# A change to a kernel

A Trainium2 kernel in raw Bass. Each change is traced through the code before it is run; then its result is given, and at the end why.

## The inputs

From the reference program:

~~~python
D_MODEL = 1024
BATCH = 1
SEQ = 256
DEPTH = 2
CHUNK = 64
PLE_DIM = 256
EPS = 1e-6
N_EVEN = (DEPTH + 1) // 2
N_ODD = DEPTH // 2
MIX_WIDTH = D_MODEL
A_HEADS = 8
A_HEAD_DIM = MIX_WIDTH // 2 // A_HEADS
A_WIDTH = A_HEADS * A_HEAD_DIM
GMLP_BLOCK = 128
B_WIDTH = MIX_WIDTH - A_WIDTH
CONV_W = 3
AB_IN = 2 * A_WIDTH + 3 * B_WIDTH
C_HEAD_DIM = 128
C_HEADS = D_MODEL // C_HEAD_DIM
C_WIDTH = C_HEADS * C_HEAD_DIM
D_FF = ((8 * D_MODEL // 3 + 127) // 128) * 128
N_EXPERTS = 8
TOP_K = 2
E_FF = 7 * D_MODEL // 2
kernel_name = "hybrid_gmlp_shortconv_hgrn2_moe_trunk"
_drawn_inputs = setup_inputs
def setup_inputs(seed: int = 0) -> dict:
    key = jax.random.key(seed)
    ks = iter(jax.random.split(key, 32))
    f32 = jnp.float32
    def nrm(shape, scale):
        return jax.random.normal(next(ks), shape, f32) * scale
    return {
        "x": nrm((BATCH, SEQ, D_MODEL), 1.0),
        "p": nrm((DEPTH, BATCH, SEQ, PLE_DIM), 1.0),
        "norm_g": 1.0 + nrm((DEPTH, 4, D_MODEL), 0.1),
        "w_in_ab": nrm((N_EVEN, D_MODEL, AB_IN), D_MODEL ** -0.5),
        "a_ln_g": 1.0 + nrm((N_EVEN, A_WIDTH), 0.1),
        "a_ln_b": nrm((N_EVEN, A_WIDTH), 0.1),
        "a_ws": nrm((N_EVEN, A_HEADS, GMLP_BLOCK, GMLP_BLOCK), GMLP_BLOCK ** -0.5),
        "a_bs": 1.0 + nrm((N_EVEN, A_HEADS, GMLP_BLOCK), 0.1),
        "b_conv": nrm((N_EVEN, CONV_W, B_WIDTH), CONV_W ** -0.5),
        "w_out_ab": nrm((N_EVEN, MIX_WIDTH, D_MODEL), MIX_WIDTH ** -0.5),
        "ffn_w_gu": nrm((N_EVEN, D_MODEL, 2 * D_FF), D_MODEL ** -0.5),
        "ffn_w_down": nrm((N_EVEN, D_FF, D_MODEL), D_FF ** -0.5),
        "w_in_c": nrm((N_ODD, D_MODEL, 4 * C_WIDTH), D_MODEL ** -0.5),
        "lb_param": nrm((DEPTH, C_WIDTH), 0.5),
        "c_onorm_g": 1.0 + nrm((N_ODD, C_WIDTH), 0.1),
        "w_out_c": nrm((N_ODD, C_WIDTH, D_MODEL), C_WIDTH ** -0.5),
        "w_router": nrm((N_ODD, D_MODEL, N_EXPERTS), D_MODEL ** -0.5),
        "b_router": nrm((N_ODD, N_EXPERTS), 0.01),
        "e_w_gu": nrm((N_ODD, N_EXPERTS, D_MODEL, 2 * E_FF), D_MODEL ** -0.5),
        "e_w_down": nrm((N_ODD, N_EXPERTS, E_FF, D_MODEL), E_FF ** -0.5),
        "ple_w_proj": nrm((DEPTH, PLE_DIM, D_MODEL), PLE_DIM ** -0.5),
        "ple_w_gate": nrm((DEPTH, D_MODEL, D_MODEL), D_MODEL ** -0.5),
    }
def setup_inputs(seed=0):
    import zlib
    import numpy as np
    out = dict(_drawn_inputs(seed))
    spreads = {}
    factors = {}
    for name, (base, spread) in spreads.items():
        noise = np.random.default_rng([zlib.crc32(name.encode()), seed]).standard_normal(out[name].shape)
        drawn = base * np.exp(spread * noise) if base else spread * noise
        out[name] = __import__('jax').numpy.asarray(drawn.astype(out[name].dtype))
    for name, factor in factors.items():
        out[name] = (out[name] * factor).astype(out[name].dtype)
    return out
~~~

## The kernel

This version passes the check below. Parts that the changes do not touch are left out, as marked.

~~~python
from contextlib import ExitStack
import concourse.bass as bass
from concourse import mybir
ALU = mybir.AluOpType
ACT = mybir.ActivationFunctionType
AXX = mybir.AxisListType.X
F32 = mybir.dt.float32
F32R = mybir.dt.float32r
BF16 = mybir.dt.bfloat16
I32 = mybir.dt.int32
U8 = mybir.dt.uint8
P = 128
# ... lines 13 to 16 left out
N = 512
EPS = 1e-6
V_N00, V_N02, V_N10, V_N12, V_LB0, V_LB1, V_ABS, V_CONV, V_ON, V_COLS = 0, 8, 16, 24, 32, 40, 48, 56, 68, 76
def trunk(nc, x_d, pT_d, columns_d, norm_g, w_in_ab, a_ln_g, a_ln_b, wsT_d, w_out_ab, ffn_w_gu,
          ffn_w_down, w_in_c, c_onorm_g, w_out_c, w_router, b_router, e_w_gu, e_w_down,
          ple_w_proj, ple_w_gate, out_d):
    _, SEQ, D = x_d.shape
    T = SEQ // P
    KT = D // P
    HK = KT // 2
    FF = ffn_w_down.shape[1]
    FB = FF // 256
    E = e_w_down.shape[1]
    EF = e_w_down.shape[2]
    EU = EF // N
    ITEM = 6 * EU
    CAP = 88
    SLOTS = 96
    MAIN = 4 * SLOTS
    XTRA = T * P * 2 // (CAP + 1)
    assert 3 * CAP >= T * P
    ITEMS = E + XTRA
# ... lines 39 to 46 left out
    G_OUTC = G_INC + 16
    G_MOE = G_OUTC + 4
    assert G_MOE % RING == 0 and ITEM % RING == 0 and G_MOE % RAW == 0
    with ExitStack() as ctx:
        def sb(name, shape, dt=F32):
            return ctx.enter_context(nc.sbuf_tensor(name, shape, dt))
        def sem(name):
            return ctx.enter_context(nc.semaphore(name))
# ... lines 55 to 67 left out
        he_last = nc.alloc_sbuf_tensor_at("he_last", [P, MAIN], F32, offset=hT_at)
        he = sb("he", [P, MAIN])
        SC = sb("SC", [P, 9 * 1024 + 8])
        ident = sb("ident", [P, P])
        ident16 = sb("ident16", [P, P], BF16)
        ones = sb("ones", [P, P], BF16)
        before = sb("before", [P, P], BF16)
# ... lines 75 to 77 left out
        zeros = sb("zeros", [P, N], BF16)
# ... lines 79 to 91 left out
        PS = ctx.enter_context(nc.psum_tensor("PS", [P, 8, N], F32))
# ... lines 93 to 115 left out
        selT = junk[:, :].bitcast(F32).rearrange("p (t n) -> p t n", t=T)[:, :, MAIN:N]
# ... lines 117 to 133 left out
        acc = area(0, 2).rearrange("p (t n) -> p t n", t=T)
# ... lines 135 to 154 left out
        ye = raw[:, 0, 0:D]
        moved_at = SC[:, 4 * 1024 + T * P + T * P // 2:4 * 1024 + 2 * T * P]
        sel = SC[:, 4 * 1024:4 * 1024 + T * P].rearrange("p (t c) -> p t c", t=T)
        sel16 = SC[:, 4 * 1024 + T * P:4 * 1024 + T * P + T * P // 2].bitcast(BF16).rearrange("p (t c) -> p t c", t=T)
# ... lines 159 to 161 left out
        hi_done, lo_done, used = sem("hi_done"), sem("lo_done"), sem("used")
# ... lines 163 to 175 left out
        x_ready, y_half = sem("x_ready"), sem("y_half")
# ... lines 177 to 181 left out
        silu_done, h_ready, cur_step = sem("silu_done"), sem("h_ready"), sem("cur_step")
        hT_psum, hT_act, hT_ready = sem("hT_psum"), sem("hT_act"), sem("hT_ready")
        pT_act, pT_ready = sem("pT_act"), sem("pT_ready")
# ... lines 185 to 188 left out
            sem("fT_psum"), sem("fT_act"), sem("k_ready"), sem("qT_psum"), sem("qT_act"))
        qk_ready, at_done, attn_ready, gate_half = sem("qk_ready"), sem("at_done"), sem("attn_ready"), sem("gate_half")
        o_done, o_sq, o_ready = sem("o_done"), sem("o_sq"), sem("o_ready")
        met, fifth_done = sem("met"), sem("fifth_done")
        exp_ask, exp_done = sem("exp_ask"), sem("exp_done")
# ... lines 194 to 199 stand in the diff
        ye_act, sc_done, acc_done = sem("ye_act"), sem("scattered"), sem("acc_done")
        x_stored, src_ready, x_rows, rows_held = sem("x_stored"), sem("src_ready"), sem("x_rows"), sem("rows_held")
        rows_turned, rows_clear = sem("rows_turned"), sem("rows_clear")
        last_landed = sem("last_landed")
        rows_zero, rows_psum, dst_ready, y_evac, rows_written, y_loaded, y_seen = (
            sem("rows_zero"), sem("rows_psum"), sem("dst_ready"), sem("y_evac"), sem("rows_written"), sem("y_loaded"),
# ... lines 206 to 210 left out
        def raw_slot(g):
            return g % RAW if g < G_MOE else g % RING
        def raw_part(g, s):
            k = raw_slot(g)
            return raw[:, k, s * HW:(s + 1) * HW] if k < RAW else more_raw[k - RAW][:, s * HW:(s + 1) * HW]
# ... lines 216 to 226 left out
        Y_OUT, Y_FFN, Y_PLE0, Y_OUTC, Y_MOE, Y_PLE1 = 0, 2, 5, 7, 9, 10
# ... lines 228 to 244 left out
        block = ctx.enter_context(nc.Block())
        @block.sync
        def _(sp):
            def load(g, src, turns=0, first=False):
                back = RAW if g < G_MOE or first else RING
                for s in range(2):
# ... lines 251 to 254 left out
                    sp.dma_start(raw_part(g, s), src[:, part]).then_inc(raw_full[raw_slot(g)][s], 16)
# ... lines 256 to 300 left out
            def unit_gu(g, e, u, turns, first=False):
                for q in range(4):
                    if first and q == RAW:
                        sp.wait_ge(o_ready, T)
                    src = e_w_gu[bass.ds(e, 1), bass.ds(u * 4 + q, 1), :, :]
                    load_whole(g + q, src.rearrange("e g p n -> p (e g n)"), turns, first and q < RAW)
            def unit_down(g, e, u, turns):
                for j in range(2):
                    src = dn[bass.ds(e, 1), bass.ds(u * (N * D) + 2 * j * P * D, 2 * P * D)]
                    load_whole(g + j, src.rearrange("e (p m) -> p (e m)", p=P), turns)
# ... lines 311 to 320 left out
            for j in range(5):
                src = ple_w_gate[4 + j - 1] if j else ple_w_proj[1].rearrange("(p r) n -> p (r n)", p=P)
                sp.wait_ge(used, 2 * (G_MOE - RING + j + 1))
# ... lines 324 to 328 left out
            last_item = sp.value_load(itab[0:1, 0:1], min_val=E - 1, max_val=ITEMS - 1)
# ... lines 330 to 343 left out
        def _(pool):
# ... lines 345 to 356 left out
            pool.memset(zeros[:, :], 0.0).then_inc(consts, 1)
# ... lines 358 to 403 left out
            pool.memset(xg_rows[0:SLOTS, :], 0.0).then_inc(rows_clear, 1)
# ... lines 405 to 426 left out
            last_item = pool.value_load(itab[0:1, 0:1], min_val=E - 1, max_val=ITEMS - 1)
# ... lines 428 to 442 left out
        def _(pe):
# ... lines 444 to 530 left out
            for h in range(AH):
                o = PS[:, 2 + h // 4, (h % 4) * P:(h % 4 + 1) * P].rearrange("p (t d) -> p t d", t=T)
                m = pe.matmul(o, wsT[:, h, :], vc[:, :, h * AD:(h + 1) * AD], start=True, stop=True,
                              skip_group_check=True)
# ... lines 535 to 577 left out
            def ffn_last(g, n):
                pe.wait_ge(hT_ready, n)
                pe.wait_ge(lo_done, 2 * g + 2)
                for t in range(T):
                    for c in range(2):
                        for r in range(2):
                            m = down_part(g, r, c, t, False, r == 1, hT_last)
                            if t == T - 1 and c == 1:
                                m.then_inc(used, 1)
                        if not (t == T - 1 and c == 1):
                            m.then_inc(y_half, 1)
# ... lines 589 to 614 left out
            pe.wait_ge(hT_ready, FB - 1)
# ... lines 616 to 619 left out
            def proj_half(layer, g, kk, turns=0, counts=(1, 1)):
                pe.wait_ge(lo_done, turns * 2 * RING + (2 * g + kk + 1))
                for c in range(2):
                    for t in range(T):
                        a_hi, a_lo = (v[:, kk * T + t, :] for v in pT_split[layer])
                        w = slice(kk * D + c * N, kk * D + (c + 1) * N)
                        m = split_matmul(PS[:, embed_banks[layer][2 * c + t], :], a_hi, a_lo,
                                         w_hi[:, g % RING, w], w_lo[:, g % RING, w], kk == 0, kk == 1)
                if counts[kk]:
                    m.then_inc(used, counts[kk])
# ... lines 630 to 633 left out
            pe.wait_ge(pT_ready, 1)
# ... lines 635 to 643 left out
            def proj_part(n, s):
# ... lines 645 to 648 left out
                m.then_inc(used, 1)
            def proj_quarter(n, s, t):
# ... lines 651 to 654 left out
                if t == T - 1:
                    m.then_inc(used, 1)
# ... lines 657 to 663 left out
            def level(n):
                pe.wait_ge(qk_ready, n + 1)
                for hd in range(HEADS):
                    for t in range(T):
# ... lines 668 to 673 left out
                        elif n == 7:
                            c = (hd % 4 * T + t) * (P // 2)
                            half = slice(t * P, t * P + P // 2)
                            m = pe.matmul(PS[0:P // 2, level_bank(7) + hd // 4, c:c + P // 2], kT[:, hd, half],
                                          qT[:, hd, t * P + P // 2:(t + 1) * P], start=True, stop=True,
                                          skip_group_check=True)
                        elif n == 6:
                            for m_ in range(2):
                                a = m_ * (P // 2)
                                c = (hd % 4 * T + t) * (P // 2) + m_ * 32
                                m = pe.matmul(PS[a:a + 32, level_bank(6) + hd // 4, c:c + 32],
                                              kT[:, hd, t * P + a:t * P + a + 32],
                                              qT[:, hd, t * P + a + 32:t * P + a + 64], start=True, stop=True,
                                              skip_group_check=True)
# ... lines 688 to 734 left out
            def weigh_values(t):
                pe.wait_ge(attn_ready, t + 1)
                for hd in range(HEADS):
                    o = PS[:, o_bank(t) + hd // 4, (hd % 4) * P:(hd % 4 + 1) * P]
                    m = pe.matmul(o, attn[:, hd, t, :], iv[:, t, hd * HD:(hd + 1) * HD], start=True, stop=(t == 0),
                                  skip_group_check=True)
                    if t == 1:
                        m = pe.matmul(o, attx[:, hd, :], iv[:, 0, hd * HD:(hd + 1) * HD], start=False, stop=True,
                                      skip_group_check=True)
# ... lines 744 to 765 left out
            for t in range(T):
# ... lines 767 to 770 left out
                for k in range(KT):
# ... lines 772 to 775 left out
                    m = pe.matmul(PS[:, 0, t * E:(t + 1) * E], x_cols[:, t, k, :], wr[:, k, :],
                                  start=(k == 0), stop=(k == KT - 1), skip_group_check=True)
# ... lines 778 to 781 left out
            pe.matmul(PS[:, 1, 0:E], before[:, :], chosen[:, 0, :], start=True, stop=True, skip_group_check=True)
            pe.matmul(PS[:, 1, E:2 * E], before[:, :], chosen[:, 1, :], start=True, stop=False, skip_group_check=True)
            pe.matmul(PS[:, 1, E:2 * E], ones[:, :], chosen[:, 0, :], start=False, stop=True,
                      skip_group_check=True).then_inc(cnt_done, 1)
            pe.matmul(PS[:, 4, 0:E], ones[:, :], chosen[:, 0, :], start=True, stop=False, skip_group_check=True)
            pe.matmul(PS[:, 4, 0:E], ones[:, :], chosen[:, 1, :], start=False, stop=True,
                      skip_group_check=True).then_inc(total_done, 1)
            def gather(quarter):
                for k in (2 * quarter, 2 * quarter + 1):
                    for t in range(T):
                        m = pe.matmul(PS[:, GATHERED[quarter], (k % 2) * P:(k % 2) * P + CAP], xn[:, t, k * P:(k + 1) * P],
                                      sel[:, t, 0:CAP], start=(t == 0), stop=(t == T - 1), skip_group_check=True)
# ... lines 794 to 800 stand in the diff
                for t in range(T):
                    for a in range(2):
                        for c in range(0, CAP, 32):
                            end = min(c + 32, CAP)
# ... lines 805 to 817 stand in the diff
                paired = w.rearrange("p (j c r) -> p j r c", j=2, r=2)
                for b in range(4):
                    for f in range(4):
                        m = pe.matmul(PS[32 * f:32 * (f + 1), side, b * SLOTS:b * SLOTS + CAP], paired[:, b // 2, b % 2, 32 * f:32 * (f + 1)],
                                      xe[:, k, :], start=(k == 0 and b == 0), stop=(k == KT - 1), skip_group_check=True)
                return m
            def unit_gu(g, turns, sides=(0, 1), quarters=False):
                for side in sides:
                    for k in range(KT):
                        h, j = k // HK, k % HK
                        if quarters and j % 2 == 0:
                            pe.wait_ge((xg_act, xg_ready)[j // 2], h + 1)
                        granule = g + 2 * side + h
                        if j == 0:
                            landed(granule, turns)
                        m = feature_strips(side, k, raw_part(granule, j // 2)[:, j % 2 * N:(j % 2 + 1) * N])
                        if j % 2:
# ... lines 835 to 917 stand in the diff
            for quarter in range(4):
                gather(quarter)
            unit_gu(G_MOE, 0, (0,), True)
# ... lines 921 to 938 stand in the diff
                scatter(1, c)
            turn_x(4, 0, True)
            hold(6, 0)
            for t in range(T):
                for j in range(4):
                    if t == 0 and j == 2:
                        turn_x(4, 1, True)
                    seg(G_MOE + 1 + j, OUT_FINAL + j // 2, j % 2, t, j % 2 == 0, j % 2 == 1, 5 * T, j % 2 == 1)
        @block.scalar
        def _(act):
            def hi(g, turns=0):
                for s in range(2):
                    part = slice(s * HW, (s + 1) * HW)
                    if g >= RING:
                        act.wait_ge(used, turns * 2 * RING + (2 * (g - RING) + s + 1))
                    act.wait_ge(raw_full[raw_slot(g)][s], raw_count(g, turns))
                    act.activation(w_hi[:, g % RING, part], raw_part(g, s), ACT.Copy).then_inc(hi_done, 1)
            def product(g, turns=0):
                act.wait_ge(used, turns * 2 * RING + 2 * g)
# ... lines 958 to 960 left out
            def xT_half(t, n, v, b, final=False):
                act.wait_ge(xT_psum, 2 * T * n + 2 * t + b + 1)
                if v is None:
                    act.activation(xT_hi[:, HK * b:HK * (b + 1), t * P:(t + 1) * P],
                                   PS[:, tile_bank(t, final) + b, :].rearrange("p (k c) -> p k c", k=HK),
                                   ACT.Copy).then_inc(xT_act, 1)
# ... lines 967 to 1018 left out
            act.activation(cT[:, :, 2:SEQ + 2], PS[:, 2:4, :].rearrange("p b (k s) -> p (b k) s", k=2),
                           ACT.Copy).then_inc(cT_ready, 1)
# ... lines 1021 to 1023 left out
            act.activation(xT_hi[:, HK:KT, :], ybT, ACT.Copy).then_inc(yb_act, 1)
# ... lines 1025 to 1028 left out
            act.activation(xT_hi[:, 0:HK, :], PS[:, 0:2, :].rearrange("p b (k s) -> p (b k) s", k=2),
                           ACT.Copy).then_inc(ya_act, 1)
            his(14, 16)
            for c in range(2):
                act.wait_ge(y_half, Y_OUT + c + 1)
# ... lines 1034 to 1043 left out
            def silu(b):
# ... lines 1045 to 1047 left out
                m.then_inc(silu_done, 1)
            def hT(n, b):
                act.wait_ge(hT_psum, n)
                act.activation(hT_hi[:, :], PS[:, b, :], ACT.Copy).then_inc(hT_act, 1)
# ... lines 1052 to 1080 left out
            act.wait_ge(hT_psum, FB)
            act.activation(hT_last[0], PS[:, 0, :].rearrange("p (k c) -> p k c", k=HK), ACT.Copy).then_inc(hT_act, 1)
            def pT(n):
                act.wait_ge(p_full, 16 * n)
                act.activation(pT_split[n - 1][0], pT_in.rearrange("p (k c) -> p k c", c=P), ACT.Copy).then_inc(pT_act, 1)
# ... lines 1086 to 1089 left out
            for c in range(2):
                act.wait_ge(y_half, Y_FFN + c + 1)
                square_psum(0, c)
            act.wait_ge(y_half, Y_FFN + 3)
# ... lines 1094 to 1101 left out
            for t in range(T):
                if t:
                    his(54, 56)
                for c in range(2):
                    if t == 0:
                        act.wait_ge(y_half, Y_PLE0 + c + 1)
# ... lines 1108 to 1156 left out
            act.activation(attn[0:P // 2, :, :, P // 2:P].rearrange("p h t n -> p (h t) n"),
                           PS[0:P // 2, level_bank(7):level_bank(7) + 2, :].rearrange("p b (g n) -> p (b g) n", n=P // 2),
                           ACT.Copy).then_inc(attn_ready, 1)
# ... lines 1160 to 1179 left out
            def x_columns(t):
                act.wait_ge(xT_psum, 2 * T * 5 + 2 * t + 2)
                act.activation(x_cols[:, t, HK:KT, :],
                               PS[:, tile_bank(t, False) + 1, :].rearrange("p (k c) -> p k c", k=HK), ACT.Copy).then_inc(columns_by_act, 1)
            def scale_x(t):
                act.wait_ge(rstd_ready, 3 * T + t + 1)
                act.activation(xn[:, t, :], x[:, t, :], ACT.Copy, scale=rstd(3, t)).then_inc(xn_ready, 1)
            for c in range(2):
                act.wait_ge(y_half, Y_OUTC + c + 1)
# ... lines 1189 to 1200 left out
            for quarter in (0, 2):
                act.wait_ge(gat_done, quarter + 1)
                for k in (2 * quarter, 2 * quarter + 1):
                    m = act.activation(xe[:, k, :], PS[:, GATHERED[quarter], (k % 2) * P:(k % 2) * P + CAP], ACT.Copy,
# ... lines 1205 to 1208 left out
            def xg(n):
                act.wait_ge(rows_turned, n)
                for k in range(HK):
                    m = act.activation(xe[:, k, :], xg_turned[:, k, 0:CAP], ACT.Copy,
                                       scale=vcol[:, V_N12 + k:V_N12 + k + 1])
                m.then_inc(go_act, 1)
            def unit_silu():
                act.activation(sg[:, 0:MAIN].rearrange("p (b c) -> p b c", c=SLOTS)[:, :, 0:CAP], gate_out, ACT.Silu).then_inc(silu_done, 1)
            def hi_last(j):
                for s in range(2):
# ... lines 1219 to 1247 stand in the diff
                        act.sem_inc(go_act, 1)
                if last:
# ... lines 1250 to 1255 stand in the diff
                    for t in range(T):
                        act.activation(acc[:, t, :], acc[:, t, :], ACT.Copy, scale=by_rank[:, 0, t:t + 1]).then_inc(acc_scaled, 1)
                else:
                    with act.Fori(0, EU - 2) as u:
                        unit(u, False)
                unit(EU - 2, None if last else True)
            item(0, False, True)
            act.wait_ge(table_ready, 1)
            last_item = act.value_load(itab[0:1, 0:1], min_val=E - 1, max_val=ITEMS - 1)
            with act.Fori(1, last_item) as i:
# ... lines 1266 to 1277 stand in the diff
                    square_y(t, c, acc[:, t, c * N:(c + 1) * N])
            square_acc(0)
            xT_half(0, 6, None, 0, True)
            product(G_MOE + 1, ended)
            xT_half(0, 6, None, 1, True)
            square_acc(1)
            for c in range(2):
                act.wait_ge(y_half, Y_PLE1 + c + 1)
# ... lines 1286 to 1288 left out
            for c in range(2):
                product(G_MOE + 3 + 2 * c, ended)
                gate(1, c, True)
        @block.vector
        def _(dve):
# ... lines 1294 to 1297 left out
            def settle():
                dve.wait_ge(dve_step, count[0])
# ... lines 1300 to 1329 left out
            def weigh_y(t, c, gains, src):
                dve.wait_ge(gain_full, 16 * {1: 1, 2: 2, 4: 3, 5: 4}[gains])
                m = dve.tensor_tensor(yx[:, t, c, :] if gains == 5 else yg[t][:, c, :], src, gain[:, c * N:(c + 1) * N], ALU.mult)
                emit(m)
                if t == T - 1 and c == 1 and gains < 5:
                    settle()
                    dve.sem_inc(gain_free, 1)
# ... lines 1337 to 1346 stand in the diff
                    xc = x[:, t, c * N:(c + 1) * N]
                    dve.scalar_tensor_tensor(out=xc, in0=yx[:, t, c, :] if stage == 4 else yg[t][:, c, :], scalar=y_rstd(t), in1=xc,
                                             op0=ALU.mult, op1=ALU.add).then_inc(x_ready, 1)
            def xT_half(t, n, v, b, final=False):
                dve.wait_ge(xT_act, 2 * T * (5 if final else n) + 2 * t + b + 1)
                if v is None:
# ... lines 1353 to 1377 left out
            dve.sem_inc(exp_ask, 1)
# ... lines 1379 to 1415 left out
            dve.wait_ge(used, 2 * (G_AB + 6))
# ... lines 1417 to 1443 left out
            dve.sem_inc(ybT_ready, 1)
# ... lines 1445 to 1464 left out
            for c in range(2):
                dve.wait_ge(y_half, Y_OUT + c + 1)
# ... lines 1467 to 1471 left out
            for c in range(2):
                dve.wait_ge(used, 2 * (G_OUT + 3 + c))
# ... lines 1474 to 1482 left out
            def hidden(n, b):
                dve.wait_ge(silu_done, n)
# ... lines 1485 to 1488 left out
                m.then_inc(h_ready, 1)
            def hT(n, b):
                dve.wait_ge(hT_act, n)
                dve.tensor_tensor(hT_lo[:, :], PS[:, b, :], hT_hi[:, :].bitcast(F32), ALU.subtract).then_inc(hT_ready, 1)
# ... lines 1493 to 1515 left out
            dve.wait_ge(hT_act, FB)
            dve.tensor_tensor(hT_last[1], PS[:, 0, :].rearrange("p (k c) -> p k c", k=HK), hT_last[0].bitcast(F32),
                              ALU.subtract).then_inc(hT_ready, 1)
            def pT(n):
                dve.wait_ge(pT_act, n)
                up, low = pT_split[n - 1]
                dve.tensor_tensor(low, pT_in.rearrange("p (k c) -> p k c", c=P), up.bitcast(F32),
                                  ALU.subtract).then_inc(pT_ready, 1)
# ... lines 1524 to 1532 left out
            for c in range(2):
                dve.wait_ge(y_half, Y_FFN + c + 1)
# ... lines 1535 to 1537 left out
            dve.wait_ge(y_half, Y_FFN + 3)
            weigh_psum(1, 0, 2)
            dve.wait_ge(used, 2 * G_PLE0)
# ... lines 1541 to 1655 left out
            for c in range(2):
                dve.wait_ge(y_half, Y_OUTC + c + 1)
# ... lines 1658 to 1664 left out
            for c in range(2):
                dve.wait_ge(used, 2 * (G_OUTC + 2 + 2 * c))
# ... lines 1667 to 1692 left out
            dve.sem_inc(lg_max, 1)
# ... lines 1694 to 1701 left out
            m.then_inc(sel_ready, 1)
            dve.wait_ge(sel_ready, 1)
# ... lines 1704 to 1727 left out
            def compare():
                for t in range(T):
                    m = dve.tensor_scalar(sel16[:, t, 0:CAP], iota_c[:, 0:CAP], cur[:, 0, t:t + 1], None, ALU.is_equal)
                m.then_inc(sel_ready, 1)
# ... lines 1732 to 1738 left out
            def xg(n):
# ... lines 1740 to 1743 left out
                m.then_inc(go_dve, 1)
# ... lines 1745 to 1747 left out
            def unit_hidden(n):
                dve.wait_ge(silu_done, n)
                dve.wait_ge(hT_ready, n - 1)
                dve.tensor_tensor(hid_cols[:, :, 0:CAP], sg[:, 0:MAIN].rearrange("p (b c) -> p b c", c=SLOTS)[:, :, 0:CAP], up_out,
                                  ALU.mult).then_inc(h_ready, 1)
            def unit_turn(n, finished=None, block=he):
                dve.wait_ge(h_ready, n)
                if finished is not None:
                    dve.wait_ge(used, finished)
                dve.tensor_copy(block[:, :], hh[:, 0:MAIN]).then_inc(hT_ready, 1)
            def lo_last(j):
                for s in range(2):
                    part = slice(s * HW, (s + 1) * HW)
                    dve.wait_ge(hi_done, 2 * (G_MOE + j) + s + 1)
                    dve.tensor_tensor(w_lo[:, j, part], last_raw[:, j, part], w_hi[:, j, part].bitcast(F32),
                                      ALU.subtract).then_inc(lo_done, 1)
            def tables():
                dve.wait_ge(lg_exp, 1)
                step(dve.tensor_tensor(ex, ex, chosen, ALU.mult))
                step(dve.tensor_reduce(mx, ex.rearrange(tE, t=T), AXX, ALU.add))
                step(dve.reciprocal(mx, mx))
                step(dve.tensor_tensor(gates.rearrange(tE, t=T), ex.rearrange(tE, t=T), mx.unsqueeze(2).broadcast_to([P, T, E]),
                                       ALU.mult))
                step(dve.tensor_copy(tab[1][:, :, 1:E + 1], gates.rearrange(tE, t=T)))
                head = rt[:, 368:368 + 2 + XTRA]
                whiches = [rt[:, a:a + XTRA * E].rearrange("p (j e) -> p j e", j=XTRA) for a in (192, 128)]
                which = whiches[0]
                named = moved_at[:, 0:XTRA * E].rearrange("p (j e) -> p j e", j=XTRA)
                moved = moved_at[:, 0:XTRA * T * E].rearrange("p (j t e) -> p j t e", j=XTRA, t=T)
                ordinal = [rt[:, 112 + k * XTRA:112 + (k + 1) * XTRA] for k in range(2)]
                every = [P, XTRA, T, E]
                for k in range(2):
                    step(dve.tensor_tensor(pair, later, by_col(overs[k]), ALU.mult))
                    step(dve.tensor_reduce(places[k], pair, AXX, ALU.add))
                    step(dve.tensor_reduce(head[:, k:k + 1], overs[k], AXX, ALU.add))
                step(dve.tensor_scalar(places[1], places[1], head[:, 0:1], None, ALU.add))
                step(dve.tensor_scalar(head[:, 0:1], head[:, 0:1], head[:, 1:2], float(E - 1), ALU.add, ALU.add))
                emit(dve.memset(head[:, 1:2], float(E - 1)))
                for k in range(2):
                    step(dve.tensor_tensor(whiches[k], places[k].unsqueeze(1).broadcast_to([P, XTRA, E]),
                                           iota_c[:, 0:XTRA].unsqueeze(2).broadcast_to([P, XTRA, E]), ALU.is_equal))
                    step(dve.tensor_tensor(whiches[k], whiches[k], overs[k].unsqueeze(1).broadcast_to([P, XTRA, E]), ALU.mult))
                    step(dve.tensor_reduce(ordinal[k], whiches[k], AXX, ALU.add))
                step(dve.scalar_tensor_tensor(out=ordinal[0], in0=ordinal[1], scalar=2.0, in1=ordinal[0], op0=ALU.mult,
                                              op1=ALU.add))
                step(dve.tensor_scalar(ordinal[0], ordinal[0], float(CAP), None, ALU.mult))
                step(dve.tensor_tensor(which, whiches[0], whiches[1], ALU.add))
                step(dve.tensor_tensor(named, which, iota_c[:, 0:E].unsqueeze(1).broadcast_to([P, XTRA, E]), ALU.mult))
                step(dve.tensor_reduce(head[:, 2:2 + XTRA], named, AXX, ALU.add))
                further, further_rank = (v[:, :, E + 1:E + 1 + XTRA] for v in (row, row_rank))
                for v, extra in ((slot.rearrange(tE, t=T), tab[0][:, :, E + 1:E + 1 + XTRA]),
                                 (gates.rearrange(tE, t=T), tab[1][:, :, E + 1:E + 1 + XTRA]), (rows, further),
                                 (row_ranks, further_rank)):
                    step(dve.tensor_tensor(moved, v.unsqueeze(1).broadcast_to(every),
                                           which.unsqueeze(2).broadcast_to(every), ALU.mult))
                    step(dve.tensor_reduce(extra.rearrange("p t j -> p j t"), moved, AXX, ALU.add))
                passed = ordinal[0].unsqueeze(1).broadcast_to([P, T, XTRA])
                emit(dve.tensor_tensor(further, further, passed, ALU.add))
                step(dve.tensor_tensor(tab[0][:, :, E + 1:E + 1 + XTRA], tab[0][:, :, E + 1:E + 1 + XTRA], passed,
                                       ALU.subtract))
                dve.tensor_copy(itab[0:1, 0:2 + XTRA], head[0:1, :]).then_inc(table_ready, 1)
            def rank_gates(last_item):
                dve.wait_ge(rows_psum, last_item + 1)
                dve.wait_ge(dst_ready, last_item + 1)
# ... lines 1812 to 1816 left out
                dve.sem_inc(rank_ready, 1)
            def add_rows():
                for t in range(T):
                    dve.wait_ge(acc_scaled, t + 1)
                    dve.scalar_tensor_tensor(out=acc[:, t, :], in0=xn[:, t, :], scalar=by_rank[:, 1, t:t + 1],
                                             in1=acc[:, t, :], op0=ALU.mult, op1=ALU.add).then_inc(acc_done, 1)
                dve.wait_ge(acc_done, T)
            def next_rows(i):
                dve.wait_ge(rows_psum, i + 1)
                dve.wait_ge(dst_ready, i + 1)
                dve.tensor_scalar(held[0:CAP, :], PS[0:CAP, 3, 0:1], marks[0:CAP, 3:4], None, ALU.add).then_inc(rows_held, 1)
# ... lines 1828 to 1830 left out
            def item(i, last):
                if not last:
                    dve.wait_ge(rows_psum, i + 2)
                    dve.tensor_scalar(origin[0:CAP, :], PS[0:CAP, 3, 1:2], float(SEQ), None, ALU.add).then_inc(src_ready, 1)
                def unit(u, end):
                    unit_hidden(i * EU + u + (FB + 2))
                    if end:
                        xg(i + 1)
                    else:
                        dve.sem_inc(go_dve, 1)
                    if end:
                        dve.wait_ge(rows_held, i + 1)
                        dve.wait_ge(rows_written, i * 16 + 16)
# ... lines 1844 to 1850 stand in the diff
                    rank_gates(i)
# ... lines 1852 to 1857 stand in the diff
                    with dve.Fori(0, EU - 2) as u:
                        unit(u, False)
                    turn_xg(i + 1)
                unit(EU - 2, None if last else True)
                if not last:
                    unit_hidden(i * EU + EU + (FB + 1))
                    dve.sem_inc(go_dve, 1)
# ... lines 1865 to 1875 stand in the diff
            with dve.Fori(1, last_item) as i:
# ... lines 1877 to 1911 stand in the diff
            embed_half(1, 0, 1)
            embed(1, 1)
_INS = ["x", "p", "norm_g", "w_in_ab", "a_ln_g", "a_ln_b", "a_ws", "a_bs", "b_conv", "w_out_ab", "ffn_w_gu",
        "ffn_w_down", "w_in_c", "lb_param", "c_onorm_g", "w_out_c", "w_router", "b_router", "e_w_gu", "e_w_down",
        "ple_w_proj", "ple_w_gate"]
_LAID_OUT = ["x", "pT", "columns", "norm_g", "w_in_ab", "a_ln_g", "a_ln_b", "a_wsT", "w_out_ab", "ffn_w_gu",
# ... lines 1918 to 1954 left out
~~~

## The check

Each version is built for the chip and then run in the instruction-level simulator with its race detector on. The run must end, and the outputs must be finite and agree with the reference within bounds. A version can fail by a data race, a semaphore race, a deadlock, NaN or inf, wrong values, a read of memory that it has not written, or a refusal by the build. The simulator fills memory that was never written with NaN and refuses most reads of bytes that still belong to an earlier tile.

## Change 1, to the kernel above

~~~diff
--- before.py
+++ after.py
@@ -194,6 +194,7 @@
         lg_done, lg_max, lg_exp, sel_cnt, cnt_done, table_ready = (
             sem("lg_done"), sem("lg_max"), sem("lg_exp"), sem("sel_cnt"), sem("cnt_done"), sem("table_ready"))
         sel_ready, tsel_psum, selT_ready = sem("sel_ready"), sem("tsel_psum"), sem("selT_ready")
+        y_clear = sem("y_clear")
         gat_done, xg_act, xg_ready = sem("gathered"), sem("xg_act"), sem("xg_ready")
         ye_rest = sem("ye_rest")
         go_act, go_dve = sem("go_act"), sem("go_dve")
@@ -794,7 +795,7 @@
                 m.then_inc(gat_done, 1)
             def turn_sel():
                 for t in range(T):
-                    m = pe.matmul(PS[0:CAP, 3, t * P:(t + 1) * P], sel16[:, t, 0:CAP], ident16[:, :], start=True, stop=True,
+                    m = pe.matmul(PS[0:CAP, 2, t * P:(t + 1) * P], sel16[:, t, 0:CAP], ident16[:, :], start=True, stop=True,
                                   skip_group_check=True)
                 m.then_inc(tsel_psum, 1)
             def turn_rows():
@@ -805,13 +806,6 @@
                             m = pe.matmul(PS[c:end, 3, 0:2], sel16[:, t, c:end], pick[:, t, a, :],
                                           start=(t == 0 and a == 0), stop=(t == T - 1 and a == 1), skip_group_check=True)
                 m.then_inc(rows_psum, 1)
-            def strips(bank, tokens, w, start, stop):
-                for k in range(SLOTS // 32):
-                    pe.matmul(PS[SLOTS:P, bank, k * P:(k + 1) * P], tokens[k], w[:, MAIN:N], start=start and k == 0, stop=stop,
-                              skip_group_check=True)
-                    m = pe.matmul(PS[32 * k:32 * (k + 1), bank, 0:MAIN], tokens[k], w[:, 0:MAIN], start=start, stop=stop,
-                                  skip_group_check=True)
-                return m
             def landed(g, turns):
                 pe.wait_ge(raw_full[raw_slot(g)][0], raw_count(g, turns))
             def feature_strips(side, k, w):
@@ -835,83 +829,57 @@
                             m.then_inc(used, 1)
             def turned_tokens(b, block=he):
                 return [block[:, b * SLOTS + a:b * SLOTS + a + 32] for a in range(0, SLOTS, 32)]
-            def down_round(g, j, r, c, start, stop, block=he):
-                return strips(4 + c, turned_tokens(2 * j + r, block), raw_part(g + j, r)[:, c * N:(c + 1) * N], start, stop)
-            def wide_round(g, j, r, start):
-                tokens, w = turned_tokens(2 * j + r), raw_part(g + j, r)
-                def bank4(k):
-                    return pe.matmul(PS[32 * k:32 * (k + 1), 4, :], tokens[k], w[:, 0:N], start=start, stop=True,
-                                     skip_group_check=True)
-                def bank5(k):
-                    return pe.matmul(PS[32 * k:32 * (k + 1), 5, 0:N // 2], tokens[k], w[:, N:N + N // 2], start=start,
-                                     stop=True, skip_group_check=True)
-                def rest(k):
-                    c = k % 2 * (N // 2)
-                    return pe.matmul(PS[SLOTS:P, 4 + k // 2, c:c + N // 2], tokens[k], w[:, N + N // 2:2 * N],
-                                     start=start and k != 1, stop=True, skip_group_check=True)
-                rest(0)
-                bank4(0)
-                bank5(1)
-                rest(1)
-                bank4(1)
-                bank5(2)
-                rest(2)
-                bank5(0)
-                return bank4(2)
-            def unit_down(g, n, turns, first=False):
+            def bank4(k, tokens, w):
+                return pe.matmul(PS[32 * k:32 * (k + 1), 4, :], tokens[k], w[:, 0:N], start=False, stop=True,
+                                 skip_group_check=True)
+            def bank5(k, tokens, w):
+                return pe.matmul(PS[32 * k:32 * (k + 1), 5, 0:N // 2], tokens[k], w[:, N:N + N // 2], start=False,
+                                 stop=True, skip_group_check=True)
+            def rest(k, tokens, w):
+                c = k % 2 * (N // 2)
+                return pe.matmul(PS[SLOTS:P, 4 + k // 2, c:c + N // 2], tokens[k], w[:, N + N // 2:2 * N], start=False,
+                                 stop=True, skip_group_check=True)
+            def wide_round(g, j, r):
+                both = turned_tokens(2 * j + r), raw_part(g + j, r)
+                rest(0, *both)
+                bank4(0, *both)
+                bank5(1, *both)
+                rest(1, *both)
+                bank4(1, *both)
+                bank5(2, *both)
+                rest(2, *both)
+                bank5(0, *both)
+                return bank4(2, *both)
+            def unit_down(g, n, turns):
                 pe.wait_ge(hT_ready, n)
                 for j in range(2):
                     landed(g + j, turns)
                     for r in range(2):
-                        m = wide_round(g, j, r, first and j == 0 and r == 0)
-                        m.then_inc(used, 1)
-            def unit_down_last(g, n, turns, first=False):
-                pe.wait_ge(hT_ready, n)
-                for j in range(2):
-                    landed(g + j, turns)
-                    for r in range(2):
-                        for c in range(2):
-                            m = down_round(g, j, r, c, first and j == 0 and r == 0, True)
-                        m.then_inc(used, 1)
+                        wide_round(g, j, r).then_inc(used, 1)
             def last_down(g, n, turns):
                 pe.wait_ge(hT_ready, n)
-                for j, r, c in ((0, 0, 0), (0, 0, 1), (0, 1, 0), (0, 1, 1), (1, 0, 0), (1, 1, 0), (1, 0, 1), (1, 1, 1)):
-                    if r == 0 and c == 0:
-                        landed(g + j, turns)
-                    m = down_round(g, j, r, c, False, j == 1 and r == 1, he_last)
-                    if c == 1:
-                        m.then_inc(used, 1)
-                    elif j == 1 and r == 1:
-                        m.then_inc(y_half, 1)
-            def item(i, last, first=False):
-                if first:
-                    pe.wait_ge(silu_done, FB + 1)
-                    unit_gu(G_MOE + 4, 0, (0,))
-                else:
-                    pe.wait_ge(h_ready, i * EU + (FB + 1))
-                    unit_gu(G_MOE + 4, i * EU, (0,))
-                if last:
-                    turn_sel()
-                else:
-                    pe.wait_ge(sel_ready, i + 3)
-                    turn_rows()
-                if first:
-                    pe.wait_ge(h_ready, FB + 1)
-                unit_gu(G_MOE + 4, i * EU, (1,))
-                pe.wait_ge(y_evac, i + 1)
-                down = unit_down_last if last else unit_down
-                down(G_MOE + 8, i * EU + (FB + 1), i * EU, True)
-                with pe.Fori(1, EU - 1 if last else EU) as u:
-                    pe.wait_ge(go_act, i * EU + u)
-                    pe.wait_ge(go_dve, i * EU + u)
-                    pe.wait_ge(h_ready, i * EU + u + (FB + 1))
-                    unit_gu(G_MOE + 4, i * EU + u)
-                    down(G_MOE + 8, i * EU + u + (FB + 1), i * EU + u)
-                if last:
-                    pe.wait_ge(pT_ready, 2)
-                    proj_half(1, G_MOE, 0, 0, (0, 2))
-                    pe.wait_ge(selT_ready, 1)
-                    last_down(G_MOE + ITEM - 2, i * EU + (FB + EU), i * EU)
+                rounds = [(turned_tokens(2 * j + r, he_last), raw_part(g + j, r)) for j in range(2) for r in range(2)]
+                for n, both in enumerate(rounds):
+                    if n % 2 == 0:
+                        landed(g + n // 2, turns)
+                    bank4(0, *both)
+                    rest(0, *both)
+                    bank4(1, *both)
+                    rest(1, *both)
+                    m = bank4(2, *both)
+                m.then_inc(y_half, 1)
+                for both in rounds:
+                    bank5(0, *both)
+                    rest(2, *both)
+                    bank5(1, *both)
+                    bank5(2, *both).then_inc(used, 1)
+            def unit(n):
+                pe.wait_ge(go_act, n + 1)
+                pe.wait_ge(go_dve, n + 1)
+                pe.wait_ge(h_ready, n + (FB + 1))
+                unit_gu(G_MOE + 4, n)
+                pe.wait_ge(y_clear, n + 1)
+                unit_down(G_MOE + 8, n + (FB + 1), n)
             warm(3)
             pe.wait_ge(xn_ready, T)
             pe.wait_ge(sel_ready, 1)
@@ -921,18 +889,27 @@
             pe.wait_ge(sel_ready, 2)
             turn_rows()
             unit_gu(G_MOE, 0, (1,))
-            item(0, False, True)
             pe.wait_ge(table_ready, 1)
             last_item = pe.value_load(itab[0:1, 0:1], min_val=E - 1, max_val=ITEMS - 1)
-            with pe.Fori(1, last_item) as i:
-                item(i, False)
-            item(last_item, True)
+            with pe.Fori(0, last_item + 1) as i:
+                pe.wait_ge(sel_ready, i + 3)
+                turn_rows()
+                with pe.Fori(0, EU - (i >= last_item)) as u:
+                    unit(i * EU + u)
+            turn_sel()
+            pe.wait_ge(pT_ready, 2)
+            pe.wait_ge(h_ready, last_item * EU + (EU + FB))
+            proj_half(1, G_MOE, 0, 0, (0, 2))
+            last_down(G_MOE + ITEM - 2, last_item * EU + (FB + EU), last_item * EU)
             def scatter(t, c):
                 pe.matmul(PS[:, (4, 1)[t] + c, :], selT[0:CAP, t, :], ye[0:CAP, c * N:(c + 1) * N], start=True, stop=True,
                           skip_group_check=True).then_inc(sc_done, 1)
             for c in range(2):
                 pe.wait_ge(ye_act, c + 1)
-                pe.wait_ge(ye_rest, c + 1)
+                if c == 0:
+                    pe.wait_ge(selT_ready, 1)
+                else:
+                    pe.wait_ge(ye_rest, 2)
                 scatter(0, c)
             proj_half(1, G_MOE, 1, 0, (0, 2))
             for c in range(2):
@@ -1219,29 +1196,28 @@
                     part = slice(s * HW, (s + 1) * HW)
                     act.activation(w_hi[:, j, part], last_raw[:, j, part], ACT.Copy).then_inc(hi_done, 1)
             act.activation(wr[:, 0, 0:1], ones[:, 0:1], ACT.Silu)
-            def output(g, turns):
+            def output(i, g, turns):
                 product(g, turns)
                 banks = PS[:, 4:6, :].rearrange("p b n -> p (b n)")
                 act.activation(yo[0:SLOTS, 0:768], banks[0:SLOTS, 0:768], ACT.Copy)
                 for k in range(3):
                     m = act.activation(yo[32 * k:32 * (k + 1), 768:D], banks[SLOTS:P, 256 * k:256 * (k + 1)], ACT.Copy)
                 m.then_inc(y_evac, 1)
+                act.wait_ge(y_evac, i + 1)
+                for c in range(2):
+                    m = act.activation(PS[:, 4 + c, :], zeros[:, :], ACT.Copy)
+                m.then_inc(y_clear, 1)
             def item(i, last, first=False):
                 product(G_MOE + 2, i * EU)
                 unit_silu()
+                act.sem_inc(go_act, 1)
                 if not first:
-                    act.sem_inc(go_act, 1)
                     act.wait_ge(rows_written, i * 16)
-                output(G_MOE + 4, i * EU)
-                if last:
-                    act.wait_ge(tsel_psum, 1)
-                    act.activation(selT[0:CAP, :, :], PS[0:CAP, 3, 0:T * P].rearrange("p (t c) -> p t c", t=T),
-                                   ACT.Copy).then_inc(selT_ready, 1)
+                output(i, G_MOE + 4, i * EU)
                 def unit(u, end):
                     product(G_MOE + 8, i * EU + u)
                     unit_silu()
-                    if last and end is None:
-                        pT(2)
+                    act.sem_inc(y_clear, 1)
                     if end:
                         xg(i + 1)
                     else:
@@ -1250,6 +1226,8 @@
                     act.wait_ge(last_landed, 16 * 5)
                     for u in range(EU - 2):
                         unit(u, False)
+                        if u == 0:
+                            pT(2)
                         hi_last(u)
                     act.wait_ge(rank_ready, 1)
                     act.wait_ge(y_loaded, 32)
@@ -1266,12 +1244,13 @@
                 item(i, False)
             item(last_item, True)
             ended = last_item * EU + EU
-            for c in range(2):
-                if c == 0:
-                    act.wait_ge(y_half, Y_MOE + 1)
-                else:
-                    product(G_MOE, ended)
-                act.activation(ye[0:SLOTS, c * N:c * N + MAIN], PS[0:SLOTS, 4 + c, 0:MAIN], ACT.Copy).then_inc(ye_act, 1)
+            act.wait_ge(tsel_psum, 1)
+            act.activation(selT[0:CAP, :, :], PS[0:CAP, 2, 0:T * P].rearrange("p (t c) -> p t c", t=T),
+                           ACT.Copy).then_inc(selT_ready, 1)
+            act.wait_ge(y_half, Y_MOE + 1)
+            act.activation(ye[0:SLOTS, 0:N], PS[0:SLOTS, 4, :], ACT.Copy).then_inc(ye_act, 1)
+            product(G_MOE, ended)
+            act.activation(ye[0:SLOTS, N:N + N // 2], PS[0:SLOTS, 5, 0:N // 2], ACT.Copy).then_inc(ye_act, 1)
             def square_acc(t):
                 for c in range(2):
                     act.wait_ge(acc_done, T + 2 * t + c + 1)
@@ -1337,10 +1316,12 @@
             def weigh_psum(t, c, gains):
                 dve.wait_ge(y_squared, 2 * T * {1: 0, 2: 1, 4: 2}[gains] + 2 * t + c + 1)
                 weigh_y(t, c, gains, PS[:, 4 + 2 * t + c, :])
-            def stats_y(k, t):
+            def stats_y(k, t, meanwhile=None):
                 dve.wait_ge(y_squared, 2 * T * k + 2 * t + 2)
                 dve.tensor_scalar(mean("y", k, t), ss[:, t:t + 1], ss[:, T + t:T + t + 1], EPS, ALU.add,
                                   ALU.add).then_inc(mean_ready, 1)
+                if meanwhile is not None:
+                    meanwhile()
                 dve.wait_ge(y_rstd_ready, T * k + t + 1)
             def add_y(stage, t):
                 for c in range(2):
@@ -1844,7 +1825,6 @@
                         dve.tensor_copy(dst[0:CAP, :], held[0:CAP, :]).then_inc(dst_ready, 1)
                     if last and end is None:
                         unit_turn(i * EU + u + (FB + 2), None, he_last)
-                        pT(2)
                     else:
                         unit_turn(i * EU + u + (FB + 2), (i * EU + u) * (2 * RING) + 2 * (G_MOE + 10))
                 if last:
@@ -1852,6 +1832,8 @@
                 if last:
                     for u in range(EU - 2):
                         unit(u, False)
+                        if u == 0:
+                            pT(2)
                         lo_last(u)
                     add_rows()
                 else:
@@ -1865,11 +1847,12 @@
             def last_turn(i):
                 unit_turn(i * EU + (FB + 1), (i * EU - 1) * (2 * RING) + 2 * (G_MOE + 10))
             step(dve.memset(hid_cols[:, :, CAP:SLOTS], 0.0))
+            tables()
             dve.wait_ge(used, 2 * (G_MOE + 4))
             unit_hidden(FB + 1)
+            dve.sem_inc(go_dve, 1)
             next_rows(0)
             unit_turn(FB + 1)
-            tables()
             item(0, False)
             dve.wait_ge(table_ready, 1)
             last_item = dve.value_load(itab[0:1, 0:1], min_val=E - 1, max_val=ITEMS - 1)
@@ -1877,35 +1860,38 @@
                 next_rows(i)
                 last_turn(i)
                 item(i, False)
+            dve.sem_inc(sel_ready, 1)
             last_turn(last_item)
             item(last_item, True)
             ended = last_item * EU + EU
-            for c in range(2):
-                if c == 0:
+            for k in range(3):
+                if k == 0:
                     dve.wait_ge(y_half, Y_MOE + 1)
-                else:
+                elif k == 2:
                     dve.wait_ge(used, ended * 2 * RING + 2 * G_MOE)
-                for k in range(3):
-                    m = dve.tensor_copy(ye[32 * k:32 * (k + 1), c * N + MAIN:(c + 1) * N], PS[SLOTS:P, 4 + c, k * P:(k + 1) * P])
-                m.then_inc(ye_rest, 1)
+                c = k % 2 * (N // 2)
+                m = dve.tensor_copy(ye[32 * k:32 * (k + 1), N + N // 2:2 * N], PS[SLOTS:P, 4 + k // 2, c:c + N // 2])
+                if k:
+                    m.then_inc(ye_rest, 1)
             def add_acc(t):
                 for c in range(2):
                     dve.wait_ge(sc_done, 2 * t + c + 1)
                     part = acc[:, t, c * N:(c + 1) * N]
                     dve.scalar_tensor_tensor(out=part, in0=PS[:, (4, 1)[t] + c, :], scalar=cur[:, 0, t:t + 1], in1=part,
                                              op0=ALU.mult, op1=ALU.add).then_inc(acc_done, 1)
-            def weigh_acc(t):
-                for c in range(2):
-                    dve.wait_ge(acc_done, T + 2 * t + c + 1)
-                    weigh_y(t, c, 5, acc[:, t, c * N:(c + 1) * N])
+            def weigh_acc(t, c):
+                dve.wait_ge(acc_done, T + 2 * t + c + 1)
+                weigh_y(t, c, 5, acc[:, t, c * N:(c + 1) * N])
             add_acc(0)
-            weigh_acc(0)
-            stats_y(3, 0)
+            weigh_acc(0, 0)
+            stats_y(3, 0, lambda: weigh_acc(0, 1))
+            settle()
             add_y(4, 0)
             add_acc(1)
             xT(0, 6, None, True)
-            weigh_acc(1)
-            stats_y(3, 1)
+            weigh_acc(1, 0)
+            stats_y(3, 1, lambda: weigh_acc(1, 1))
+            settle()
             add_y(4, 1)
             embed_half(1, 0, 0)
             xT(1, 6, None, True)
~~~

### Trace

1. Hunks in order.
 - Adds semaphore `y_clear`.
 - `turn_sel` moves from bank 3 to bank 2.
 - `strips` is removed.
 - The down rounds become `bank4`/`bank5`/`rest` on banks 4 and 5, all with `start=False`. The order in `last_down` changes.
 - PE's `item` is replaced by a `Fori(0, last_item + 1)` over `unit(n)`. `turn_rows` now also runs in the last item.
 - Scatter waits change: c=0 waits `selT_ready`, and only c=1 waits `ye_rest`.
 - ACT `output` zeroes banks 4 and 5 and increments `y_clear`. `go_act` is now incremented after the first silu in item 0 too.
 - ACT units increment `y_clear`, and `pT(2)` moves.
 - `selT` is copied from bank 2 at the end, and `ye` is copied as 512 + 256 columns.
 - DVE: `stats_y` takes a callback, `pT(2)` moves, `tables()` moves earlier, and `sem_inc` is added on `go_dve` and `sel_ready`.
 - DVE copies the `ye` rest in three pieces, and `weigh_acc` is split.

2. Can the down sums be right with no `start=True`? `output` runs `act.activation(PS[:, 4 + c, :], zeros[:, :], ACT.Copy)` for c=0,1. The Trainium skill's PSUM page says engine writes leave has_written alone, and that a seed of 0 is safe whether the bit is set or clear. In one round quadrant 3 of bank 4 takes `rest(0)` at columns 0:256 and `rest(1)` at 256:512, and bank 5 takes `rest(2)` at 0:256. The columns are disjoint. `bank4(k)` and `bank5(k)` use quadrants 0 to 2. Either bit state gives the sum. The source `zeros` is BF16 [128, 512] from the Pool memset under `consts`, and the destination is F32, so both operands are legal.

3. Does the clear wait for the evacuation? The last of the `yo` copies carries `y_evac`, and ACT waits for `y_evac >= i + 1` before zeroing. The previous item's down is covered by `product(G_MOE + 4, i*EU)`. That is 12·i·EU + 2(G_MOE+4), the value after the previous unit's down at G_MOE+10 with one turn fewer. The two agree.

4. `y_clear` counts with EU = 3584/512 = 7. Item 0 gives 1 from `output`, then units 0..5 give 6 more, so 7. PE waits 1..7. Item 1's `output` makes 8, and PE unit n=7 waits 8. The last item runs 6 PE units and needs last·7 + 6 of last·7 + 7 available. There is no deadlock.

5. Can a later `act.sem_inc(y_clear, 1)` meet the wait meant for the zeroing? Before it ACT waits for `product(G_MOE + 8, n)`, which PE's `unit_gu` satisfies before PE waits on `y_clear`, then issues `unit_silu`. No wait on `y_clear` or on the zeroing's completion stands between. The PSUM page says an increment by the sequencer alone does not signal completion. Whether `sem_inc` is of that sort is not printed. For comparison, `go_act` mixes both kinds, but its next increment depends on PE passing the earlier one. This stays a possible fault.

6. First unit: PE needs `go_act >= 1` and `go_dve >= 1`. ACT increments `go_act` after the first silu, and DVE increments `go_dve` after `unit_hidden(FB + 1)`. `sel_ready >= 3` comes from the compare around `next_rows(0)`, whose lines are partly left out. `tables()` now runs before that `unit_hidden` and asks only for `lg_exp`. PE's `value_load` waits for `table_ready`, which DVE gives without needing a unit from PE. No cycle shows.

7. Extra `turn_rows` in the last item waits for `sel_ready >= last_item + 3`. DVE's `sem_inc(sel_ready, 1)` after its loop supplies it. The last loop trip waited for `rows_psum >= i + 2`, so PE had already taken the previous value, and no mixed increment arises there. `rank_gates` waits only for `rows_psum >= last_item + 1` and `dst_ready >= last_item + 1`, so it is not ordered after the extra turn. Its body is left out. The old code already let `turn_sel` overwrite bank 3 at that time. What else it touches stays undecided.

8. `turn_sel` on bank 2: it runs after the loop, ACT waits for `tsel_psum`, and `scatter(1, 1)`, which writes bank 2, comes after PE's `selT_ready` wait. That closes reuse of bank 2 by scatter. `he_last` and `hT_ready` for n = last·EU + FB + EU are covered by `last_down`'s wait.

9. `last_down` finishes every bank 4 product first: `bank4` 0, 1, 2 plus `rest(0)` and `rest(1)` over four rounds, then `y_half`. Bank 5 follows and ends with `used`. MATMULs complete in program order by the TensorE page, so `y_half` covers all of bank 4, quadrant 3 included.

10. Evacuation. On `y_half`, ACT copies `PS[0:SLOTS, 4, :]` to `ye[0:96, 0:512]` and gives `ye_act` 1. On the same `y_half`, DVE does k=0: `PS[SLOTS:P, 4, 0:256]` to `ye[0:32, 768:1024]`, with no increment. Then k=1: `PS[SLOTS:P, 4, 256:512]` to `ye[32:64, 768:1024]`, giving `ye_rest` 1. k=2 reads bank 5 after `used` and gives `ye_rest` 2. Columns 768:1024 are not needed by scatter c=0, but the source bytes are in bank 4.

11. What does `scatter(0, 0)` overwrite? It writes `PS[:, (4, 1)[0] + 0, :]`, which is bank 4, all 128 partitions, all 512 columns, with `start=True`. Its waits are `ye_act >= 1` and, for c == 0, `selT_ready >= 1`. Both come from ACT. `ye_rest` is asked for only at c=1. Before the change `pe.wait_ge(ye_rest, c + 1)` covered c=0.

12. Could another wait order the two DVE reads of bank 4 before that write? Between `last_down` and `scatter(0, 0)` PE waits on nothing from DVE. ACT between `y_half` and its `ye_act` 1 waits on nothing from DVE either. `selT_ready` follows only `tsel_psum`. DVE's k=0 and k=1 copies start from the same `y_half` as ACT's single copy. So a TensorE write to bank 4, partitions 96:128, is unordered with two VectorE reads there. The PSUM page calls same bank and quadrant a collision with wrong read data.

13. Remaining: `scatter(0, 1)` on bank 5 waits for `ye_act` 2 and `ye_rest` 2, covering both readers. The `stats_y` callback runs between the mean and the `y_rstd_ready` wait, followed by `settle()`, so `yx` is complete before `add_y`.

14. Weighing: step 12 is an unordered write and read on printed lines, in every schedule and with no gate elsewhere. Steps 5 and 7 rest on how `sem_inc` is modelled or on unprinted lines. The forecast is a data race on PSUM bank 4 between `scatter(0, 0)` and DVE's k=0 and k=1 copies, with the mixed increments of `y_clear` as the lesser alternative.

Verdict before the run: it fails with a data race (chance of passing: 6 in 100).

### Result

The version failed with a semaphore race.

~~~text
SemaphoreRace: Activation (I-5190) increments semaphore 199:y_clear from 1 to 2 and is not ordered after PE (I-4198)'s wait for it >= 1, which can be met by Activation (I-5176) (incremented it to 1) and also by this update: on hardware the wait may pass after either.
~~~

## Trying a fix

Step 5: Activation (I-5176), the zeroing, takes `y_clear` to 1, and I-5190, `act.sem_inc(y_clear, 1)`, takes it to 2, unordered after PE (I-4198)'s wait. Counting zeroings alone, one per item, cures it. Step 12's unordered scatter also needs `ye_rest`.

~~~diff
--- before.py
+++ after.py
@@ -874,10 +874,10 @@
                     bank5(1, *both)
                     bank5(2, *both).then_inc(used, 1)
-            def unit(n):
+            def unit(i, n):
                 pe.wait_ge(go_act, n + 1)
                 pe.wait_ge(go_dve, n + 1)
                 pe.wait_ge(h_ready, n + (FB + 1))
                 unit_gu(G_MOE + 4, n)
-                pe.wait_ge(y_clear, n + 1)
+                pe.wait_ge(y_clear, i + 1)
                 unit_down(G_MOE + 8, n + (FB + 1), n)
             warm(3)
@@ -896,5 +896,5 @@
                 turn_rows()
                 with pe.Fori(0, EU - (i >= last_item)) as u:
-                    unit(i * EU + u)
+                    unit(i, i * EU + u)
             turn_sel()
             pe.wait_ge(pT_ready, 2)
@@ -907,8 +907,7 @@
             for c in range(2):
                 pe.wait_ge(ye_act, c + 1)
+                pe.wait_ge(ye_rest, c + 1)
                 if c == 0:
                     pe.wait_ge(selT_ready, 1)
-                else:
-                    pe.wait_ge(ye_rest, 2)
                 scatter(0, c)
             proj_half(1, G_MOE, 1, 0, (0, 2))
@@ -1218,5 +1217,4 @@
                     product(G_MOE + 8, i * EU + u)
                     unit_silu()
-                    act.sem_inc(y_clear, 1)
                     if end:
                         xg(i + 1)
~~~

Item i now waits for `y_clear >= i + 1`. The next increment follows `product(G_MOE + 4, (i + 1) * EU)`, which needs the downs behind that wait, so it is ordered. `ye_rest >= 1` covers both vector reads of bank 4 and closes no cycle, since they need only `y_half`. The remaining risk is a hidden fault in left-out lines, around the extra `turn_rows`, the earlier `tables()` or the moved `pT(2)`. Chance of passing: 70 in 100.

The patched version passed the check.

The run confirms that the patched version is clean in the simulator; it was not run on a chip. The patch cures the `y_clear` order. It keeps the zeroing, the `start=False` rounds and one loop over items. What it gives up is the start of `scatter(0, 0)` without DVE's bank 4 copies, an overlap that was itself unordered. No run tested the `ye_rest` hunk alone, so its need rests on the printed lines.

## Why change 1 failed

An increment that a wait for at least a count did not count is safe when it is ordered after that wait, or after the increments that the wait counted. The added `sem_inc` had neither: `product(G_MOE + 8, 0)` is met at the end of `unit_gu`, before PE's wait, and does not stand for the zeroing's completion. Before the change PE waited for `y_evac`, which only the copies in `output` raise, once per item, each time after the previous item's last down.

A chip could be harmed. The PSUM page counts semaphore operations as sequencer instructions, which wait for dispatch only. The increment could therefore release `wide_round` while banks 4 and 5 are still being zeroed: lost sums or a collision (not run). Where the zeroing has already completed, this race would leave the data right.

The trace in hindsight. Step 5 reached the spot and left it "a possible fault". It found that `unit_gu` satisfies `product(G_MOE + 8, n)` "before PE waits on `y_clear`" and that nothing stands between, so the increment is not ordered after that wait. It then asked whether `sem_inc` is a sequencer operation, calling that not printed. The PSUM page lists semaphore operations as such, and the same step had already found that no wait on the zeroing stands between. Its own comparison shows the difference: PE waits on `go_act` before `unit_gu`, but on `y_clear` after it.

Step 14 then ranked this below bank 4, although it occurs in item 0's first unit and the scatter only after the last item.

Steps 10 to 12 describe a second gap that the code supports: `scatter(0, 0)` overwrites bank 4 without waiting for DVE's two reads. It was not reported, and this gap alone was not run. The patched version does not have it: `pe.wait_ge(ye_rest, c + 1)` returns, and `ye_rest` 1 comes with k=1, after k=0 on the same in-order engine.

To carry over. When a change adds an increment to a semaphore on which another engine waits for a lower count, find what releases the added increment. Check that it is ordered after that wait, or after the completion of the work whose increments the wait counted; either one is enough. Rank such a race by its first trip.
